# A change to a kernel

A Trainium2 kernel in raw Bass. Each change is traced through the code before it is run; then its result is given, and at the end why.

## The inputs

From the reference program:

~~~python
D_MODEL = 1024
BATCH = 1
SEQ = 512
DEPTH = 2
GRID_W = 64
CTX_LEN = 256
EPS = 1e-6
F32 = jnp.float32
HEAD_DIM = 64
GROUP_W = D_MODEL // 2
D_FF = 256 * ((8 * D_MODEL // 3 + 255) // 256)
N_MOD = 9
NA_HEADS = GROUP_W // HEAD_DIM
NA_WIN_R = 8
NA_WIN_C = 16
NA_QBLK = 16
NA_STRIP = NA_QBLK + NA_WIN_C
SSD_HEADS = GROUP_W // HEAD_DIM
SSD_P = HEAD_DIM
SSD_GROUPS = 2
SSD_STATE = 128
SSD_CONV = 4
SSD_CHUNK = 128
SSD_CONV_CH = GROUP_W + 2 * SSD_GROUPS * SSD_STATE
LRU_W = GROUP_W
LRU_BLOCKS = LRU_W // HEAD_DIM
LRU_BS = LRU_W // LRU_BLOCKS
LRU_CONV = 4
LRU_C = 8.0
DIFF_HEADS = GROUP_W // (2 * HEAD_DIM)
DIFF_QBLK = 128
ROPE_BASE = 10000.0
AB_SPLITS = (GROUP_W, GROUP_W, GROUP_W, GROUP_W, SSD_CONV_CH, 2 * SSD_HEADS)
AB_IN = sum(AB_SPLITS)
CD_SPLITS = (LRU_W, LRU_W, GROUP_W, GROUP_W, GROUP_W)
CD_IN = sum(CD_SPLITS)
kernel_name = 'hybrid_na_ssd_rglru_diffattn_prefix_dit'
~~~

The reference program's inputs, by name, type and shape:

~~~text
x: float32 [1, 512, 1024]
c: float32 [1, 1024]
ctx: float32 [1, 256, 1024]
c_ctx: float32 [1024]
w_mod: float32 [2, 1024, 9216]
b_mod: float32 [2, 9216]
norm_g: float32 [2, 3, 1024]
ffn_w1: float32 [2, 2, 1024, 2816]
ffn_w3: float32 [2, 2, 1024, 2816]
ffn_w2: float32 [2, 2, 2816, 1024]
ab_w_in: float32 [1, 1024, 3088]
ab_w_out: float32 [1, 1024, 1024]
na_q_g: float32 [1, 64]
na_k_g: float32 [1, 64]
na_rpb: float32 [1, 8, 15, 31]
ssd_conv_w: float32 [1, 4, 1024]
ssd_conv_b: float32 [1, 1024]
ssd_dt_bias: float32 [1, 2, 8]
ssd_a_log: float32 [1, 2, 8]
ssd_d: float32 [1, 8]
ssd_norm_g: float32 [1, 512]
cd_w_in: float32 [1, 1024, 2560]
cd_w_out: float32 [1, 1024, 1024]
lru_conv_w: float32 [1, 4, 512]
lru_conv_b: float32 [1, 512]
lru_wa: float32 [1, 2, 8, 64, 64]
lru_ba: float32 [1, 2, 512]
lru_wx: float32 [1, 2, 8, 64, 64]
lru_bx: float32 [1, 2, 512]
lru_lambda: float32 [1, 2, 512]
diff_q_g: float32 [1, 64]
diff_k_g: float32 [1, 64]
diff_lambda: float32 [1, 4, 64]
diff_subln_g: float32 [1, 128]
~~~

## The kernel

This version passes the check below. Parts that the changes do not touch are left out, as marked.

~~~python
from contextlib import ExitStack
import numpy as np
import concourse.bass as bass
import concourse.mybir as mybir
from concourse.alu_op_type import AluOpType as ALU
F32 = mybir.dt.float32
F32R = mybir.dt.float32r
ACT = mybir.ActivationFunctionType
AX = mybir.AxisListType
P = 128
D = 1024
NLAT, NCTX = 512, 256
# ... lines 13 to 55 left out
    PCOL[_name] = (_c, _c + _n)
    _c += _n
NPAR = _c
CCOL = {n: (i * P, (i + 1) * P) for i, n in enumerate(("ident", "ones", "blk", "trif", "trib", "swap"))}
NCON = 6 * P
def build(nc, dr):
    ctx = ExitStack()
    with ctx:
        arena0 = 2048
        def at(name, shape, word, dt=F32):
            return nc.alloc_sbuf_tensor_at(name, shape, dt, offset=arena0 + 4 * word)
        w = 0
        x = at("x", [P, KC, T], w); w += KC * T
        XH = w
        xh = at("xh", [P, KC, T], w, F32R); w += KC * T
        XL = w
        xl = at("xl", [P, KC, T], w, F32R); w += KC * T
        H = w
        hh = at("hh", [P, FH, T], w, F32R); w += FH * T
        hl = at("hl", [P, FH, T], w, F32R); w += FH * T
        MR = w
        mraw = at("mraw", [P, 3, D], w); w += 3 * D
        raw = [at(f"raw{s}", [P, FH * P], w + s * FH * P) for s in range(2)]; w += 2 * FH * P
        wh = [at(f"wh{s}", [P, FH * P], w + s * FH * P, F32R) for s in range(2)]; w += 2 * FH * P
        wl = [at(f"wl{s}", [P, FH * P], w + s * FH * P, F32R) for s in range(2)]; w += 2 * FH * P
        TB = w
        tmp = [at(f"tmp{s}", [P, T], w + s * T) for s in range(4)]; w += 4 * T + 32
        g1s, hf = tmp[0], tmp[1]
        vn = (tmp[0], tmp[1])
        yn = (tmp[2], tmp[3])
        SQ = w
        sq = [at(f"sq{s}", [P, T], w + s * T) for s in range(2)]; w += 2 * T
        ssq = at("ssq", [P, T], w); w += T
        rstd = at("rstd", [P, T], w); w += T
        con = at("con", [P, NCON], w); w += NCON
        par = at("par", [P, NPAR], w); w += (NPAR + 7) // 8 * 8
        M = at("M", [P, 2 * NMT, 2], w); w += 4 * NMT
        modA = at("modA", [P, 6, KC, 2], w); w += 6 * KC * 2
        modG = at("modG", [P, 6, KC, 2], w); w += 6 * KC * 2
        sc = at("sc", [P, KC, 2], w); w += 2 * KC
        blkr = at("blkr", [P, P], w, F32R); w += P
        eps = at("eps", [P, 1], w); w += 8
        FREE = w
        LIMIT = (229368 - arena0) // 4
        def cst(n):
            return con[:, CCOL[n][0]:CCOL[n][1]]
        def pr(n):
            return par[:, PCOL[n][0]:PCOL[n][1]]
        mini = [at(f"mini{j}", [P, D], XH + j * D) for j in range(2 * KC)]
        gmini = [at(f"gmini{s}", [P, 4, D], H + 4 * D + s * 8 * D) for s in range(2)]
        scb0 = at("scb0", [P, 2, D], MR)
        scb = at("scb", [P, 2, D], SQ)
        w = H
        kq = at("kq", [P, 8, T], w); w += 8 * T
        zs = at("zs", [P, 4, T], w); w += 4 * T
        cv = at("cv", [P, 8, T], w); w += 8 * T
        dtT = at("dtT", [16, T], H + 8 * T)
        VT0 = w
        vT = at("vT", [P, 4, T], w); w += 4 * T
        assert w <= MR + 3 * D
        ABX = w
        pad = [at(f"pad{s}", [P, 774], TB + s * 776) for s in range(2)]
        cb = [at(f"cb{s}", [P, 771], TB + (2 + s) * 776) for s in range(2)]
        sqh, sql = at("sqh", [P, T], TB + 2 * 776, F32R), at("sql", [P, T], TB + 3 * 776, F32R)
        vsa = at("vsa", [P, 6, 512], XH + 4 * T)
        vsb = at("vsb", [P, 4, 512], XL + 4 * T)
        nsS = [at(f"nsS{s}", [P, 512], VT0 + s * 512) for s in range(2)]
        nsP = [at(f"nsP{s}", [P, 512], VT0 + 1024 + s * 512) for s in range(2)]
        nsT = [at(f"nsT{s}", [P, 512], VT0 + 2048 + s * 512) for s in range(2)]
# ... lines 125 to 130 stand in the diff
        xst = at("xst", [P, NT, 512], H)
        bst = at("bst", [P, NT, 256], H + 3072)
        xw = [at(f"xw{s}", [P, 512], H + 4608 + s * 512) for s in range(2)]
        hm = at("hm", [P, 512], H + 5632)
        hsa = at("hsa", [P, 6, 512], XH + 4 * T)
        hsb = at("hsb", [P, 4, 512], XL + 4 * T)
        hst = [[hsa[:, s, :] for s in range(5)], [hsa[:, 5, :]] + [hsb[:, s, :] for s in range(4)]]
        gy = at("gy", [P, 4, T], VT0)
        SET = (TB, SQ)
        sL = [[at(f"sL{s}{d}", [P, 512], SET[s] + 512 * d) for d in range(2)] for s in range(2)]
        sE = [[at(f"sE{s}{d}", [P, 512], SET[s] + 1024 + 512 * d) for d in range(2)] for s in range(2)]
        xdt = [[at(f"xdt{s}{d}", [P, 256], SET[s] + 2048 + 256 * d) for d in range(2)] for s in range(2)]
        cbm = [[at(f"cbm{s}{d}", [P, 128], SET[s] + 2560 + 128 * d) for d in range(2)] for s in range(2)]
        sqg = [at(f"sqg{s}", [P, T], SQ + s * T) for s in range(2)]
        lng, rsg = at("lng", [P, T], TB), at("rsg", [P, T], TB + T)
        vg = [at(f"vg{s}", [P, T], TB + (2 + s) * T) for s in range(2)]
        w = H
        k2 = at("k2", [P, 4, T], w); w += 4 * T
        q2 = at("q2", [P, 4, NLAT], w); w += 4 * NLAT
        LR = w
        vT2 = at("vT2", [P, 4, T], w); w += 4 * T
        vtok = at("vtok", [P, NT, 512], w); w += NT * 512
        xc = at("xc", [P, 4, T], w); w += 4 * T
        gate = at("gate", [P, 4, NLAT], w); w += 4 * NLAT
        hsum = at("hsum", [P, 4, NLAT], w); w += 4 * NLAT
        rope = at("rope", [P, 2, NLAT], w); w += 2 * NLAT
        assert w <= MR + 3 * D
        lruw = at("lruw", [P, 16, P], SQ)
        lR, lA, lI, lX = ([at(f"{n}{d}", [P, T], (LR, XH + 4 * T)[d] + q * T) for d in range(2)]
                          for q, n in enumerate(("lR", "lA", "lI", "lX")))
        ATT = (TB, XL + 4 * T)
        pb = [[at(f"pb{q}{s}", [P, T], ATT[q] + s * T) for s in range(2)] for q in range(2)]
        wb = [at(f"wb{q}", [P, T], ATT[q] + 2 * T) for q in range(2)]
        wtb = [at(f"wtb{q}", [P, T], ATT[q] + 3 * T) for q in range(2)]
        ovb = [at(f"ovb{s}", [P, 512], TB + s * T) for s in range(2)]
        fw = [FREE]
        def small(name, shape, dt=F32):
            n = 1
            for s_ in shape[1:]:
                n *= s_
            t_ = at(name, shape, fw[0], dt)
            fw[0] += (n + 7) // 8 * 8
            assert fw[0] <= LIMIT, (name, fw[0], LIMIT)
            return t_
        assert FREE <= LIMIT
        wdt, wdh, wdl = small("wdt", [P, P]), small("wdh", [P, P], F32R), small("wdl", [P, P], F32R)
        TH = [P, NT, 16]
        dtu, dte, dts, dt2, dtp, dt, dA, ea = (small(n, TH) for n in ("dtu", "dte", "dts", "dt2", "dtp", "dt", "dA", "ea"))
        acs, tm, dend, cdec = (small(n, TH) for n in ("acs", "tm", "dend", "cdec"))
        qg8 = small("qg8", [P, 2])
        G = [ctx.enter_context(nc.psum_tensor(f"G{s}", [P, 1024], F32)) for s in range(2)]
        NP = ctx.enter_context(nc.psum_tensor("NP", [P, 1024], F32))
        B67 = ctx.enter_context(nc.psum_tensor("B67", [P, 1024], F32))
        B6, B7 = B67[:, 0:512], B67[:, 512:1024]
        def sem(name):
            return ctx.enter_context(nc.semaphore(name))
        par_landed, con_landed, x_landed, out_stored = sem("par_landed"), sem("con_landed"), sem("x_landed"), sem("out_stored")
        raw_landed = [sem("raw_landed0"), sem("raw_landed1")]
        hi_done, lo_done, mm_done = sem("hi_done"), sem("lo_done"), sem("mm_done")
        psum_free = [sem("psum_free0"), sem("psum_free1")]
        h_hi, h_ready = sem("h_hi"), sem("h_ready")
        mini_landed = [sem(f"mini_landed{q}") for q in range(len(MINI_GROUPS))]
        gmini_landed, gate_prep = sem("gmini_landed"), sem("gate_prep")
        mini_mm, mini_dot, mini_set = sem("mini_mm"), sem("mini_dot"), sem("mini_set")
        mod_landed = [sem(f"mod_landed{j}") for j in range(3)]
        mod_dot, mod_prod, mod_sum = sem("mod_dot"), sem("mod_prod"), sem("mod_sum")
        scb0_landed, scb0_ready, scb_landed, scb_ready = (sem("scb0_landed"), sem("scb0_ready"), sem("scb_landed"),
                                                          sem("scb_ready"))
        sc_ready, eps_set, prep_done = sem("sc_ready"), sem("eps_set"), sem("prep_done")
        sq_done, ssq_acc, norm_sum, norm_ln, rstd_ready = (sem("sq_done"), sem("ssq_acc"), sem("norm_sum"),
# ... lines 201 to 212 left out
        onq = [at(f"onq{s}", [P, 512], SQ + 2048 + 512 * s) for s in range(2)]
# ... lines 214 to 221 left out
        vt_done, vs_ready, s_done, nmax_ready, p_ready, pn_ready, tr_done, pt_ready, pv_done, inv_ready = (
            sem(n) for n in ("vt_done", "vs_ready", "s_done", "nmax_ready", "p_ready", "pn_ready", "tr_done", "pt_ready",
# ... lines 224 to 338 left out
        def _(pe):
# ... lines 340 to 343 left out
            def gemm_step(slot, k, nk, rh, rl, segs):
                W, L = wh[slot][:, k * P:(k + 1) * P], wl[slot][:, k * P:(k + 1) * P]
                if segs is HALVES:
                    def tokens(r, h):
                        return r[:, k, :].rearrange("p (j h t) -> p h j t", h=2, t=P)[:, h]
                    def bank(h):
                        return G[slot][:, 512 * h:512 * h + T // 2].rearrange("p (j t) -> p j t", t=P)
# ... lines 351 to 357 left out
                for a, b, _s in segs:
                    pe.matmul(G[slot][:, a:b], W, rh[:, k, a:b], start=(k == 0), stop=False)
                for a, b, _s in segs:
                    pe.matmul(G[slot][:, a:b], W, rl[:, k, a:b], start=False, stop=False)
                for a, b, _s in segs:
                    mm = pe.matmul(G[slot][:, a:b], L, rh[:, k, a:b], start=False, stop=(k == nk - 1))
# ... lines 364 to 380 left out
            def norm(n, segs, t=None):
                pe.wait_ge(ssq_acc, 7 * (n + 1))
                for a, b, _s in segs:
                    pe.matmul(NP[:, a:b], cst("ones"), ssq[:, a:b], start=True, stop=False)
                pe.wait_ge(sq_done, 8 * (n + 1))
                for a, b, _s in segs:
                    mm = pe.matmul(NP[:, a:b], cst("ones"), sq[1][:, a:b], start=False, stop=True)
                mm.then_inc(norm_sum, 1)
                if t is not None:
                    pe.wait_ge(psum_free[1], t // 2)
                    for _ in range(NWARM):
                        pe.matmul(G[1][:, 0:512], cst("ones"), con[:, 0:512], start=True, stop=True)
# ... lines 393 to 411 left out
            def ab_in_pe():
                b = AB
                for c in range(AB_IN_T):
                    if c == 0:
                        gemm_pair(b, xh, xl, HALVES, lambda k: pe.wait_ge(xn_ready, 8 + k + 1))
                    if c >= 2:
                        gemm(b + c, c % 2, (b + c) // 2, KC, xh, xl, SEGS if 8 <= c < 12 else HALVES)
                    i = c - 5
                    if 0 <= i < 8:
                        pe.wait_ge(sql_set, i + 1)
                        if i:
                            pe.wait_ge(kq_ln, i)
                        for a, e, _s in SEGS:
                            pe.matmul(NP[:, a:e], blkr[:], sqh[:, a:e], start=True, stop=False)
                            mm = pe.matmul(NP[:, a:e], blkr[:], sql[:, a:e], start=False, stop=True)
                        mm.then_inc(kq_sum, 1)
                    if c == 10:
                        pe.wait_ge(wdt_lo, 1)
                        for k in range(KC):
                            wk = slice(16 * k, 16 * k + 16)
                            for W, X in ((wdh, xh), (wdh, xl), (wdl, xh)):
                                for a, e, _s in SEGS:
                                    mm = pe.matmul(B67[0:16, a:e], W[:, wk], X[:, k, a:e], start=(k == 0 and X is xh and W is wdh),
                                                   stop=(k == KC - 1 and W is wdl))
                        mm.then_inc(dt_mm, 1)
                    if c == 11:
                        pe.wait_ge(dt_copied, 1)
                        for tt in range(NT):
                            mm = pe.transpose(B6[:, 16 * tt:16 * tt + 16], dtT[:, P * tt:P * tt + P], cst("ident")[0:16, 0:16])
                        mm.then_inc(dt_turned, 1)
            def na_pe():
                for s in range(2):
                    pe.wait_ge(psum_free[s], ABO // 2)
                pe.wait_ge(dt_abs, 1)
                for g in range(10):
                    if g >= 2:
                        pe.wait_ge(vs_ready, g - 1)
                    if g < 8:
                        pe.wait_ge(vst_ready, g + 1)
                    bank = (B6, B7)[g % 2]
                    for c in range(4):
                        src = (vst[g % 2][:, P * c:P * c + P] if g < 8
                               else vT[:, c, NLAT + P * (g - 8):NLAT + P * (g - 7)])
                        mm = pe.transpose(bank[:, P * c:P * c + P], src, cst("ident"))
                    mm.then_inc(vt_done, 1)
                def scores(p):
                    if 1 <= p < 17:
                        pe.wait_ge(nmax_ready, 2 * p)
                    if p >= 17:
                        pe.wait_ge(p_ready, 2 * p)
                    heads_ = []
                    for u in (2 * p, 2 * p + 1):
                        h = u % 8
                        hp = slice(64 * (h % 2), 64 * (h % 2) + 64)
                        heads_.append((G[0][:, 512 * (u % 2):512 * (u % 2) + 512], kq[hp, h // 2, :], kq[hp, 4 + h // 2, :]))
                    if p < 16:
                        n = p // 4
                        for bank, kk, qq in heads_:
                            pe.matmul(bank[:, 0:256].rearrange("p (r c) -> p r c", c=32), qq[:, P * n:P * n + P],
                                      strip(kk[:, 0:NLAT], 8, 32, STRIP0[n]), start=True, stop=True)
                        for bank, kk, qq in heads_:
                            pe.matmul(bank[:, 256:512], qq[:, P * n:P * n + P], kk[:, NLAT:T], start=True, stop=True
                                      ).then_inc(s_done, 1)
                    else:
                        for w_ in range(2):
                            for bank, kk, qq in heads_:
                                mm = pe.matmul(bank[:, 256 * w_:256 * w_ + 256], qq[:, NLAT + P * w_:NLAT + P * w_ + P],
                                               kk[:, NLAT:T], start=True, stop=True)
                                if w_ == 1:
                                    mm.then_inc(s_done, 1)
                def turn(u):
                    pe.wait_ge(pn_ready, u + 1)
# ... lines 484 to 491 stand in the diff
                    if p >= 2:
                        pe.wait_ge(na_cat, p - 1)
                    for c in range(4):
                        for u in (2 * p, 2 * p + 1):
                            h = u % 8
                            o = NP[64 * (h % 2):64 * (h % 2) + 64, 512 * (p % 2):512 * (p % 2) + 256]
                            if p < 16:
                                g, w_, first, last = (2 * (p // 4) + c if c < 2 else 6 + c), 0, c == 0, c == 3
                            else:
                                g, w_, first, last = 8 + c % 2, c // 2, c % 2 == 0, c % 2 == 1
                            mm = pe.matmul(o[:, P * w_:P * w_ + P], vtile(g)[:, 64 * h:64 * h + 64],
                                           nsT[u % 4][:, P * c:P * c + P], start=first, stop=last)
                    mm.then_inc(pv_done, 1)
                pe.wait_ge(kq_done, 8)
                for p in range(NPR + 2):
                    if p < NPR:
                        scores(p)
                    if 0 <= p - 1 < NPR:
                        turn(2 * p - 2)
                        turn(2 * p - 1)
                    if 0 <= p - 2 < NPR:
                        values(p - 2)
            def ssd_pe():
                pe.wait_ge(cv_ready, 8)
                for q in range(9):
                    if q < 2:
                        pe.wait_ge(vs_ready, 10)
                    else:
                        pe.wait_ge(tk_ready, q - 1)
                    for c in range(4):
                        tt = q if q < 6 else 2 * (q - 6) + c // 2
                        src = cv[:, c if q < 6 else 4 + c % 2, P * tt:P * tt + P]
                        mm = pe.transpose((B6, B7)[q % 2][:, P * c:P * c + P], src, cst("ident"))
                    mm.then_inc(tk_done, 1)
                pe.wait_ge(dt_set, 1)
                pe.wait_ge(na_cat, NPR)
                aout = NP[:, 0:96].rearrange("p (t c) -> p t c", c=16)
                pe.matmul(aout[:, :, 0:8], cst("trif"), dA[:, :, 0:8], start=True, stop=True)
                pe.matmul(aout[:, :, 8:16], cst("trib"), dA[:, :, 8:16], start=True, stop=True)
                pe.matmul(NP[:, 512:608], cst("ones"), dA[:].rearrange("p t c -> p (t c)"), start=True, stop=True
                          ).then_inc(acs_mm, 1)
                pe.wait_ge(tk_ready, 9)
                pe.wait_ge(pt_ready, NU)
                for s in range(5):
                    for d in range(2):
                        e = 2 * s + d
                        tt = (FWD_SEQ, BWD_SEQ)[d][s]
                        pe.wait_ge(xw_ready, e + 1)
                        if s:
                            pe.wait_ge(h_set, e - 1)
                        for g in range(2):
                            mm = pe.matmul(G[1][:, 512 * d + 256 * g:512 * d + 256 * g + 256],
                                           bst[:, tt, P * g:P * g + P], xw[e % 2][:, 256 * g:256 * g + 256],
                                           start=True, stop=True)
                        mm.then_inc(st_mm, 1)
                def prep_y(u):
                    tt, g, st = u // 2, u % 2, u % 2
                    if u < 2:
                        if u == 0:
                            pe.wait_ge(tk_ready, 9)
                            pe.wait_ge(p_ready, NU)
                        else:
                            pe.wait_ge(h_set, 10)
                    else:
                        pe.wait_ge(e_ready, 2 * (u - 1))
                        pe.wait_ge(cb_set, 2 * (u - 1))
                    tk = slice(P * tt, P * tt + P)
                    pe.matmul((B6, B7)[st][:, 0:P], cv[:, 4 + g, tk], cv[:, 6 + g, tk], start=True, stop=True)
                    for d in range(2):
                        for hh_ in range(4):
                            col = 8 * d + 4 * g + hh_
                            mm = pe.matmul(G[st][:, 512 * d + P * hh_:512 * d + P * hh_ + P],
                                           dA[:, tt, col:col + 1].to_broadcast([P, P]), cst(("trif", "trib")[d]),
                                           start=True, stop=True)
                    mm.then_inc(r_mm, 1)
                def y(u):
                    tt, g, st = u // 2, u % 2, u % 2
# ... lines 569 to 576 left out
                    for hh_ in range(4):
                        h = 4 * g + hh_
                        o = NP[64 * (h % 2):64 * (h % 2) + 64, 512 * (tt % 2) + P * (h // 2):512 * (tt % 2) + P * (h // 2) + P]
                        terms = [(xdt[st][d][:, 64 * hh_:64 * hh_ + 64], sL[st][d]) for d in range(2)]
                        for d in range(2):
                            pos = (FWD_SEQ, BWD_SEQ)[d].index(tt)
                            if pos:
                                terms.append((hst[d][pos - 1][:, 64 * h:64 * h + 64], sE[st][d]))
# ... lines 585 to 593 left out
                for c in range(4):
                    pe.wait_ge(gsq_done, c + 1)
                    for a, e, _s in SEGS:
                        mm = pe.matmul(NP[:, a:e], cst("ones"), sqg[c % 2][:, a:e], start=(c == 0), stop=(c == 3))
# ... lines 598 to 614 left out
            def cd_in_pe():
                for c in range(CD_IN_T):
# ... lines 617 to 620 left out
                    if 4 <= c < 7:
                        for tt in (2 * c - 8, 2 * c - 7):
# ... lines 623 to 627 left out
                            for q in range(4):
                                mm = pe.transpose((B6, B7)[tt % 2][:, P * q:P * q + P], vT2[:, q, P * tt:P * tt + P],
                                                  cst("ident"))
                            mm.then_inc(v2_done, 1)
                    i = c - 5
                    if 0 <= i < 8:
# ... lines 634 to 639 left out
                        else:
                            pe.wait_ge(kq_sq, 16 + 4 + i + 1)
                            mm = pe.matmul(NP[:, 0:NLAT], cst("blk"), sq[i % 2][:, 0:NLAT], start=True, stop=True)
                        mm.then_inc(kq_sum, 1)
                    i = c - 7
                    if 0 <= i < 8:
# ... lines 646 to 651 left out
                        pe.matmul((B6, B7)[i % 2], cst("swap"), src, start=True, stop=True).then_inc(rope_mm, 1)
            def cd_mid_pe():
# ... lines 654 to 657 left out
                def gates(p_):
# ... lines 659 to 662 left out
                    for d in range(2):
                        for g in range(2):
                            if d:
                                pe.wait_ge(gate_sig, 4 * p_ + 1 + g)
                            for a, e, _s in SEGS:
                                mm = pe.matmul(G[g][:, a:e], lruw[:, 8 * g + 4 * d + p_, :], xc[:, p_, a:e],
                                               start=True, stop=True)
                            mm.then_inc(gate_mm, 1)
                def scores(a):
                    qt, h = a // 4, a % 4
                    for s in range(2):
# ... lines 674 to 677 left out
                        hp = slice(64 * s, 64 * s + 64)
                        for b_, e, _s in SEGS:
                            mm = pe.matmul(G[s][:, b_:e], q2[hp, h, P * qt:P * qt + P], k2[hp, h, b_:e], start=True, stop=True)
                        mm.then_inc(s2_done, 1)
                def turn(a):
# ... lines 683 to 685 left out
                    for k in range(NT):
                        mm = pe.transpose(NP[:, P * k:P * k + P], wb[a % 2][:, P * k:P * k + P], cst("ident"))
# ... lines 688 to 707 left out
                for qt in range(4):
# ... lines 709 to 711 left out
                    for h in range(4):
                        mm = pe.transpose((B6, B7)[qt % 2][:, P * h:P * h + P], onq[qt][:, P * h:P * h + P], cst("ident"))
# ... lines 714 to 728 left out
            for j in PE_MINI:
# ... lines 730 to 733 left out
                for k in range(KC):
                    mm = pe.matmul(G[0][:, 2 * j:2 * j + 2], mini[j][:, k * P:(k + 1) * P], sc[:, k, :],
# ... lines 736 to 756 left out
        def _(act):
# ... lines 758 to 781 left out
            def up(b, hb, look, mods, ns):
                def pair(i, nk, late=None, late_more=True, now=None, more=True):
# ... lines 784 to 787 left out
                    up_out, up_in = (by_block(g1s[:, 0:T]), from_banks(G[0], 0, T)) if ns == T else (g1s[:, 0:ns], G[0][:, 0:ns])
# ... lines 789 to 844 left out
            def ab_in_act():
# ... lines 846 to 854 left out
                def silu_conv(i):
                    act.wait_ge(conv_done, i + 1)
                    for a, e, o in ((0, NLAT, 0), (NLAT, T, 3)):
                        ins = act.activation(cv[:, i, a:e], cb[i % 2][:, a + o:e + o], ACT.Silu,
                                             bias=pr("scb")[:, i:i + 1])
                    ins.then_inc(cv_ready, 1)
                for c in range(AB_IN_T):
# ... lines 862 to 867 left out
                    if 4 <= c < 12:
# ... lines 869 to 873 left out
                        if i == 0:
                            act.activation(blkr[:], cst("blk"), ACT.Copy)
# ... lines 876 to 882 left out
                    if 12 <= c < 20:
# ... lines 884 to 887 left out
                        act.activation(by_block(pad[i % 2][:, 2:2 + NLAT]), from_banks(G[s], 0, NLAT), ACT.Copy)
                        act.activation(by_block(pad[i % 2][:, 517:517 + NCTX]), from_banks(G[s], NLAT, T), ACT.Copy
# ... lines 890 to 897 left out
                    if c >= 20:
                        act.wait_ge(mm_done, t + 1)
                        act.activation(by_block(zs[:, c - 20, :]), from_banks(G[s], 0, T), ACT.Silu).then_inc(psum_free[s], 1)
            def na_act():
# ... lines 902 to 904 left out
                def expo(u):
                    act.wait_ge(nmax_ready, u + 1)
                    if u >= 2:
                        act.wait_ge(tr_done, u - 1)
                    st = nst[:, u % 4, :]
                    if u < 32:
                        act.activation(nsP[u % 2][:], nsS[u % 2][:], ACT.Exp, bias=st[:, 0:1], scale=-1.0, accum_out=st[:, 2:3]
                                       ).then_inc(p_ready, 1)
                    else:
                        for w_ in range(2):
                            r = slice(256 * w_, 256 * w_ + 256)
                            ins = act.activation(nsP[u % 2][:, r], G[0][:, 512 * (u % 2) + 256 * w_:512 * (u % 2) + 256 * w_ + 256],
                                                 ACT.Exp, bias=st[:, w_:w_ + 1], accum_out=st[:, 2 + w_:3 + w_])
                        ins.then_inc(p_ready, 1)
                def copy_pt(u):
                    act.wait_ge(tr_done, u + 1)
                    if u >= 4:
                        act.wait_ge(pv_done, u // 2 - 1)
                    act.activation(nsT[u % 4][:], G[1][:, 512 * (u % 2):512 * (u % 2) + 512], ACT.Copy).then_inc(pt_ready, 1)
# ... lines 924 to 934 left out
            def ssd_act():
# ... lines 936 to 942 left out
                for u in range(12):
                    st = u % 2
                    if u >= 2:
                        act.wait_ge(y_mm, u - 1)
                    for d in range(2):
                        act.wait_ge(d_ready, 8 * u + 4 * (d + 1))
                        act.activation(sE[st][d][:], G[st][:, 512 * d:512 * d + 512], ACT.Exp).then_inc(e_ready, 1)
                    for d in range(2):
                        act.activation(sL[st][d][:], sL[st][d][:], ACT.Exp).then_inc(l_ready, 1)
# ... lines 952 to 964 left out
            def cd_in_act():
# ... lines 966 to 973 left out
                def add_bias(i):
                    act.wait_ge(conv_done, 8 + i + 1)
                    for a, e, o in ((0, NLAT, 0), (NLAT, T, 3)):
                        ins = act.activation(xc[:, i, a:e], cb[i % 2][:, a + o:e + o], ACT.Identity,
                                             bias=pr("lcb")[:, i:i + 1])
                    ins.then_inc(cv_ready, 1)
                for c in range(CD_IN_T):
# ... lines 981 to 1008 left out
                    if 12 <= c < 16:
# ... lines 1010 to 1013 left out
                        act.activation(by_block(pad[i % 2][:, 2:2 + NLAT]), from_banks(G[s], 0, NLAT), ACT.Copy)
                        act.activation(by_block(pad[i % 2][:, 517:517 + NCTX]), from_banks(G[s], NLAT, T), ACT.Copy
# ... lines 1016 to 1020 left out
                    if c >= 16:
                        act.wait_ge(mm_done, t + 1)
                        act.activation(gate[:, c - 16, :], G[s][:, 0:NLAT], ACT.Gelu_apprx_tanh).then_inc(psum_free[s], 1)
            def cd_mid_act():
                act.wait_ge(coef_set, 1)
                def gates(p_):
                    for d in range(2):
                        for g, (dst, bias) in enumerate(((lR, "lba"), (lI, "lbx"))):
# ... lines 1029 to 1031 left out
                            act.activation(dst[d][:], G[g][:, 0:T], ACT.Sigmoid, bias=pr(bias)[:, 4 * d + p_:4 * d + p_ + 1]
# ... lines 1033 to 1047 left out
                def att(a):
                    if a < NA2:
                        for s in range(2):
# ... lines 1051 to 1053 left out
                            act.activation(pb[a % 2][s][:], G[s][:, 0:T], ACT.Exp, bias=st2[:, a % 4, s:s + 1],
# ... lines 1055 to 1118 left out
        def _(dve):
            chained = [0]
            def chain(ins):
                chained[0] += 1
                ins.then_inc(dve_chain, 1)
# ... lines 1124 to 1138 left out
            def bias_mods(n):
                c = slice((n // 3) * NMT + 3 * KC * (n % 3), (n // 3) * NMT + 3 * KC * (n % 3) + 3 * KC)
                chain(dve.tensor_tensor(M[:, c, :], M[:, c, :], pr("bmod")[:, c].unsqueeze(2).to_broadcast([P, 3 * KC, 2]),
                                        ALU.add))
            def up(b, hb, look, mods, ns):
                def pair(i, nk):
# ... lines 1145 to 1152 left out
                    if ns == T:
                        dve.tensor_tensor(by_block(hf[:, 0:T]), by_block(g1s[:, 0:T]), from_banks(G[1], 0, T), ALU.mult
                                          ).then_inc(psum_free[1], 1)
                    else:
                        dve.tensor_tensor(hf[:, 0:ns], g1s[:, 0:ns], G[1][:, 0:ns], ALU.mult).then_inc(psum_free[1], 1)
# ... lines 1158 to 1172 left out
            def down(d, look, same, n, segs):
                for i in range(DOWN // 2):
                    for s in range(2):
                        t = d + 2 * i + s
                        dve.wait_ge(mm_done, t + 1)
                        for a, b, c in segs:
                            j = 2 * i + s
                            if segs is SEGS and c == 0:
                                for h in range(2):
                                    xv = by_block(x[:, j, a:b])[:, :, h]
                                    dve.scalar_tensor_tensor(xv, from_banks(G[s], a, b)[:, :, h], modG[:, n, j, c:c + 1], xv,
                                                             ALU.mult, ALU.add)
                            elif segs is SEGS:
                                xv = by_block(x[:, j, a:b])[:, 0]
                                ins = dve.scalar_tensor_tensor(xv, from_banks(G[s], a, b)[:, 0], modG[:, n, j, c:c + 1], xv,
                                                               ALU.mult, ALU.add)
                            else:
                                ins = dve.scalar_tensor_tensor(x[:, j, a:b], G[s][:, a:b], modG[:, n, j, c:c + 1],
                                                               x[:, j, a:b], ALU.mult, ALU.add)
                        ins.then_inc(psum_free[s], 1)
# ... lines 1193 to 1228 left out
            def norm(n, segs):
# ... lines 1230 to 1237 left out
                for j in range(KC):
# ... lines 1239 to 1242 left out
                    for a, b, c in segs:
                        ins = dve.tensor_scalar(yn[j % 2][:, a:b], vn[j % 2][:, a:b], modA[:, n, j, c:c + 1],
                                                M[:, c0 + j, c:c + 1], ALU.mult, ALU.add)
                    ins.then_inc(aff_done, 1)
# ... lines 1247 to 1263 left out
            def ab_in_dve():
# ... lines 1265 to 1271 left out
                def conv(i):
# ... lines 1273 to 1277 left out
                    for k in range(4):
                        tap = pr("scw")[:, 4 * i + k:4 * i + k + 1]
                        if k == 0:
                            ins = dve.tensor_scalar(dst[:], src[:, 0:771], tap, None, ALU.mult)
                        else:
                            ins = dve.scalar_tensor_tensor(dst[:], src[:, k:k + 771], tap, dst[:], ALU.mult, ALU.add)
                        if k < 3:
                            ins.then_inc(conv_tap, 1)
                            dve.wait_ge(conv_tap, 3 * i + k + 1)
                    ins.then_inc(conv_done, 1)
                for c in range(AB_IN_T):
                    t, s = AB + c, c % 2
                    if c == 11:
                        dve.wait_ge(dt_mm, 1)
                        dve.tensor_copy(dtT[:], B67[0:16, 0:T]).then_inc(dt_copied, 1)
                    if 5 <= c < 13:
                        i = c - 5
                        dve.wait_ge(kq_sq, 2 * i + 2)
                        dve.tensor_tensor(sql[:], sq[i % 2][:], sqh[:].bitcast(F32), ALU.subtract).then_inc(sql_set, 1)
                    if c < 12:
                        dve.wait_ge(mm_done, t + 1)
                        dst = vT[:, c, :] if c < 4 else kq[:, c - 4, :]
                        if c < 8:
                            dve.tensor_copy(by_block(dst), from_banks(G[s], 0, T)).then_inc(psum_free[s], 1)
                        else:
                            dve.tensor_copy(dst[:, 0:NLAT].rearrange("p (n r c) -> p n r c", n=4, c=16),
                                            G[s][:, 0:NLAT].rearrange("p (r n c) -> p n r c", n=4, c=16))
                            dve.tensor_copy(dst[:, NLAT:T], G[s][:, NLAT:T]).then_inc(psum_free[s], 1)
                    split_lo(t + 2, s, KC)
                    if c == 3:
                        dve.wait_ge(wdt_hi, 1)
                        dve.tensor_tensor(wdl[:], wdt[:], wdh[:].bitcast(F32), ALU.subtract).then_inc(wdt_lo, 1)
                    if c == 4:
                        for s_ in range(2):
                            ins = dve.memset(pad[s_][:], 0.0)
                        ins.then_inc(pad_zero, 1)
                    if 5 <= c < 13:
                        kq_norm(c - 5)
                    if c == 12:
                        dve.wait_ge(dt_turned, 1)
                        bias = pr("dtb").unsqueeze(1).to_broadcast([P, NT, 16])
                        chain(dve.tensor_tensor(dt2[:], B6[:, 0:96].rearrange("p (t c) -> p t c", c=16), bias, ALU.add))
                        chain(dve.tensor_scalar(dtp[:], dt2[:], -1.0, None, ALU.mult))
                        dve.tensor_tensor(dtu[:], dt2[:], dtp[:], ALU.max).then_inc(dt_abs, 1)
                        chain(dve.tensor_scalar(dt[:], dt2[:], 0.0, None, ALU.max))
                    if 12 <= c < 20:
                        conv(c - 12)
                    if c == 20:
                        dve.wait_ge(dt_exp, 2)
                        log1p_exp(dte[:], dtu[:], dts[:], dt2[:], dtp[:])
                        chain(dve.scalar_tensor_tensor(dt[:], dtp[:], 2.0, dt[:], ALU.mult, ALU.add))
                        ab_ = ea[:, 0, :].unsqueeze(1).to_broadcast([P, NT, 16])
                        dve.scalar_tensor_tensor(dA[:], dt[:], -1.0, ab_, ALU.mult, ALU.mult).then_inc(dt_set, 1)
            def na_dve():
                dve.wait_ge(cv_ready, 8)
                for s in range(2):
                    dve.memset(bm[s][:, 256:512], 0.0).then_inc(bm_zero, 1)
                dve.wait_ge(bm_zero, 2)
                for g in range(8):
                    if g >= 2:
                        dve.wait_ge(vt_done, g - 1)
                    dve.tensor_copy(vst[g % 2][:].rearrange("p (c r w) -> p c r w", c=4, w=32),
                                    vT[:, :, 256 * (g % 2):256 * (g % 2) + 256].rearrange("p c (r w) -> p c r w", w=GRID_W)[
                                        :, :, :, STRIP0[g // 2]:STRIP0[g // 2] + 32]).then_inc(vst_ready, 1)
                def biased_max(u):
                    dve.wait_ge(s_done, u + 1)
                    st, bank = nst[:, u % 4, :], G[0][:, 512 * (u % 2):512 * (u % 2) + 512]
                    if u == 0:
                        dve.wait_ge(vs_ready, 10)
                    if u < 32:
                        dve.wait_ge(bm_ready, u + 1)
                        if u >= 2:
                            dve.wait_ge(p_ready, u - 1)
                        dve.tensor_tensor_reduce(nsS[u % 2][:], bank, bm[u % 2][:], -1.0, 3e38, ALU.add, ALU.min, st[:, 0:1]
                                                 ).then_inc(nmax_ready, 1)
                    else:
                        dve.tensor_reduce(st[:, 0:2], bank.rearrange("p (w k) -> p w k", w=2), AX.X, ALU.max, negate=True
                                          ).then_inc(nmax_ready, 1)
                def normalise(u):
                    st = nst[:, u % 4, :]
                    nw = 1 if u < 32 else 2
# ... lines 1359 to 1367 stand in the diff
                    dve.tensor_tensor(cat_view(xl, p), out_bank(p), cat_view(xh, p).bitcast(F32), ALU.subtract
                                      ).then_inc(na_cat, 1)
                for p in range(NPR + 3):
                    for s in range(2):
                        if p < NPR:
                            biased_max(2 * p + s)
                        if 0 <= 2 * p - 1 + s < NU:
                            normalise(2 * p - 1 + s)
                    if 0 <= p - 3 < NPR:
                        out_lo(p - 3)
            def ssd_dve():
                dve.wait_ge(acs_mm, 1)
                chain(dve.tensor_copy(acs[:].rearrange("p t c -> p (t c)"), NP[:, 0:96]))
                dve.tensor_tensor(tm[:].rearrange("p t c -> p (t c)"), NP[:, 512:608], acs[:].rearrange("p t c -> p (t c)"),
                                  ALU.subtract).then_inc(tm_set, 1)
                dve.wait_ge(dend_set, 2)
                dve.tensor_tensor(dend[:], dend[:], dt[:], ALU.mult).then_inc(dw_set, 1)
                for s in range(5):
                    for d in range(2):
                        e = 2 * s + d
                        tt = (FWD_SEQ, BWD_SEQ)[d][s]
                        if s:
                            if e > 2:
                                dve.wait_ge(h_set, e)
                            dve.wait_ge(h_set, e - 1)
                            dve.tensor_tensor(hm[:].rearrange("p (h q) -> p h q", q=64),
                                              hst[d][s - 1].rearrange("p (h q) -> p h q", q=64),
                                              heads(cdec[:, tt, 8 * d:8 * d + 8], 8, 64), ALU.mult).then_inc(hm_set, 1)
                            dve.wait_ge(hm_set, e - 1)
                        dve.wait_ge(st_mm, e + 1)
                        bank = G[1][:, 512 * d:512 * d + 512]
                        if s:
                            dve.tensor_tensor(hst[d][s], hm[:], bank, ALU.add).then_inc(h_set, 1)
                        else:
                            dve.tensor_copy(hst[d][s], bank).then_inc(h_set, 1)
                def decays(u):
                    tt, g, st = u // 2, u % 2, u % 2
                    dve.wait_ge(r_mm, u + 1)
                    if u >= 2:
                        dve.wait_ge(y_mm, u - 1)
                    for d in range(2):
                        dve.tensor_tensor(cbm[st][d][:], (B6, B7)[st][:, 0:P], cst(("trif", "trib")[d]), ALU.mult
                                          ).then_inc(cb_set, 1)
                    for d in range(2):
                        for hh_ in range(4):
                            col = 8 * d + 4 * g + hh_
                            r = slice(P * hh_, P * hh_ + P)
                            dve.tensor_scalar(sL[st][d][:, r], G[st][:, 512 * d + P * hh_:512 * d + P * hh_ + P],
                                              acs[:, tt, col:col + 1], 0.0, ALU.subtract, ALU.min).then_inc(d_ready, 1)
                def weights(u):
                    tt, g, st = u // 2, u % 2, u % 2
                    v3 = lambda ap: ap.rearrange("p (h i) -> p h i", h=4)
                    dve.wait_ge(cb_set, 2 * (u + 1))
                    for d in range(2):
                        dve.wait_ge(l_ready, 2 * u + d + 1)
                        dve.tensor_tensor(v3(sL[st][d][:]), v3(sL[st][d][:]),
                                          cbm[st][d][:].unsqueeze(1).to_broadcast([P, 4, P]), ALU.mult).then_inc(m_ready, 1)
                def read_y(tt):
                    dve.wait_ge(y_mm, 2 * tt + 2)
                    for c in range(4):
                        ins = dve.scalar_tensor_tensor(gy[:, c, P * tt:P * tt + P], cv[:, c, P * tt:P * tt + P],
                                                       pr("ssdd")[:, c:c + 1],
                                                       NP[:, 512 * (tt % 2) + P * c:512 * (tt % 2) + P * c + P],
                                                       ALU.mult, ALU.add)
                    ins.then_inc(y_read, 1)
                decays(0)
                for u in range(12):
                    weights(u)
                    if u + 1 < 12:
# ... lines 1437 to 1450 left out
            def cd_in_dve():
# ... lines 1452 to 1475 left out
                def conv(i):
# ... lines 1477 to 1481 left out
                    for k in range(4):
                        tap = pr("lcw")[:, 4 * i + k:4 * i + k + 1]
                        if k == 0:
                            ins = dve.tensor_scalar(dst[:], src[:, 0:771], tap, None, ALU.mult)
                        else:
                            ins = dve.scalar_tensor_tensor(dst[:], src[:, k:k + 771], tap, dst[:], ALU.mult, ALU.add)
                        if k < 3:
                            ins.then_inc(conv_tap, 1)
                            dve.wait_ge(conv_tap, 24 + 3 * i + k + 1)
                    ins.then_inc(conv_done, 1)
                for c in range(CD_IN_T):
# ... lines 1493 to 1497 left out
                    if c < 12:
                        dve.wait_ge(mm_done, t + 1)
                        if c < 8:
                            dve.tensor_copy(by_block(vT2[:, c, :] if c < 4 else k2[:, c - 4, :]), from_banks(G[s], 0, T)
                                            ).then_inc(psum_free[s], 1)
                        else:
                            dve.tensor_copy(q2[:, c - 8, :], G[s][:, 0:NLAT]).then_inc(psum_free[s], 1)
# ... lines 1505 to 1515 left out
                    if c == 4:
                        for s_ in range(2):
                            ins = dve.memset(pad[s_][:], 0.0)
                        ins.then_inc(pad_zero, 1)
# ... lines 1520 to 1525 left out
            def cd_mid_dve():
# ... lines 1527 to 1558 left out
                def att(a):
# ... lines 1560 to 1564 left out
                    if a < NA2:
                        for s in range(2):
                            dve.wait_ge(s2_done, 2 * a + s + 1)
                            dve.tensor_reduce(st2[:, a % 4, s:s + 1], G[s][:, 0:T], AX.X, ALU.max, negate=True
                                              ).then_inc(max2_ready, 1)
                    if 1 <= a <= NA2:
                        b = a - 1
                        st = st2[:, b % 4, :]
# ... lines 1573 to 1575 left out
                        dve.reciprocal(st[:, 4:6], st[:, 2:4]).then_inc(inv_ready, 1)
                        dve.wait_ge(inv_ready, NU + 2 * b + 1)
                        dve.scalar_tensor_tensor(st[:, 6:7], st[:, 5:6], dl[:, 5:6], st[:, 2:3], ALU.mult, ALU.mult
# ... lines 1579 to 1582 left out
                        dve.scalar_tensor_tensor(wb[b % 2][:], pb[b % 2][1][:], st[:, 6:7], pb[b % 2][0][:], ALU.mult, ALU.add
# ... lines 1584 to 1625 left out
            pairs = G[0][:, 0:4 * KC].rearrange("p (t s) -> p t s", s=2)
            for js, src in ((slice(1, 14, 2), pairs), (slice(0, 15, 2), M), (slice(15, 16), M)):
# ... lines 1628 to 1655 left out
        def _(pool):
# ... lines 1657 to 1678 left out
            def ab_pool():
# ... lines 1680 to 1700 left out
                def gate(tt):
                    pool.wait_ge(y_read, tt + 1)
                    tk = slice(P * tt, P * tt + P)
                    pool.tensor_tensor(gy[:, :, tk], gy[:, :, tk], zs[:, :, tk], ALU.mult).then_inc(gz_done, 1)
                for u in range(12):
                    tt, g, st = u // 2, u % 2, u % 2
# ... lines 1707 to 1710 left out
                    for d in range(2):
                        pool.tensor_tensor(xdt[st][d][:].rearrange("p (h q) -> p h q", q=64),
# ... lines 1713 to 1715 left out
                    for d in range(2):
                        pool.wait_ge(e_ready, 2 * u + d + 1)
                        v = sE[st][d][:].rearrange("p (h i) -> p h i", h=4)
# ... lines 1719 to 1755 left out
def host_arrays(a):
    f = np.float32
    def tiles(w_, cols=None):
        k, n = w_.shape
        return np.ascontiguousarray(w_.reshape(k // P, P, n // P, P).transpose(2, 1, 0, 3)).reshape(n // P, P, k)
# ... lines 1761 to 1815 left out
    con = {"ident": np.eye(P, dtype=f), "ones": np.ones((P, P), f),
# ... lines 1817 to 1844 left out
~~~

## The check

Each version is built for the chip and then run in the instruction-level simulator with its race detector on. The run must end, and the outputs must be finite and agree with the reference within bounds. A version can fail by a data race, a semaphore race, a deadlock, NaN or inf, wrong values, a read of memory that it has not written, or a refusal by the build. The simulator fills memory that was never written with NaN and refuses most reads of bytes that still belong to an earlier tile. The race detector takes semaphore waits and drains, with what follows from them, as order. Queue order serves between TensorE's matmuls and transposes, except in the row-tile case below; on another engine it does not order a compute instruction's write after an earlier compute instruction's read, whatever the distance. It also counts as data races, when nothing orders them, two engines on one PSUM bank and 32-partition quadrant, reads included; two matmuls from different row tiles of one tiling mode into one bank and quadrant; and two Pool instructions in which different Q7 cores both read or both write the same 16 partitions, the cores being counted from each operand's start partition. A wait on an engine's compute instruction covers its earlier compute instructions. Most reads of SBUF or PSUM bytes last written under another tensor's name are refused, padding included.

## Change 1, to the kernel above

~~~diff
--- before.py
+++ after.py
@@ -125,6 +125,7 @@
         nsT += [at(f"nsT{s + 2}", [P, 512], TB + 1792 + s * 512) for s in range(2)]
         rb = at("rb", [P, 8, RPB_RUN], SQ)
         bm = [at(f"bm{s}", [P, 512], TB + s * 512) for s in range(2)]
+        ndiag = [at(f"ndiag{s}", [P, 2 * P], SQ + 2304 + 2 * P * s) for s in range(2)]
         namask = at("namask", [P, 3, 256], TB + 1024)
         vst = [at(f"vst{s}", [P, 512], ABX + s * 512) for s in range(2)]
         nst = at("nst", [P, 4, 8], TB + 2816)
@@ -484,8 +485,9 @@
                     if u >= 2:
                         pe.wait_ge(pt_ready, u - 1)
                     for c in range(4):
-                        mm = pe.transpose(G[1][:, 512 * (u % 2) + P * c:512 * (u % 2) + P * c + P],
-                                          nsP[u % 2][:, P * c:P * c + P], cst("ident"))
+                        w_ = 0 if u < 32 else c // 2
+                        mm = pe.matmul(G[1][:, 512 * (u % 2) + P * c:512 * (u % 2) + P * c + P],
+                                       nsP[u % 2][:, P * c:P * c + P], ndiag[u % 2][:, P * w_:P * w_ + P], start=True, stop=True)
                     mm.then_inc(tr_done, 1)
                 def values(p):
                     pe.wait_ge(pt_ready, 2 * p + 2)
@@ -1359,9 +1361,11 @@
                     dve.wait_ge(p_ready, u + 1)
                     dve.reciprocal(st[:, 4:4 + nw], st[:, 2:2 + nw]).then_inc(inv_ready, 1)
                     dve.wait_ge(inv_ready, u + 1)
+                    if u >= 2:
+                        dve.wait_ge(tr_done, u - 1)
                     for w_ in range(nw):
-                        r = slice(0, 512) if nw == 1 else slice(256 * w_, 256 * w_ + 256)
-                        ins = dve.tensor_scalar(nsP[u % 2][:, r], nsP[u % 2][:, r], st[:, 4 + w_:5 + w_], None, ALU.mult)
+                        ins = dve.tensor_scalar(ndiag[u % 2][:, P * w_:P * w_ + P], cst("ident"), st[:, 4 + w_:5 + w_], None,
+                                                ALU.mult)
                     ins.then_inc(pn_ready, 1)
                 def out_lo(p):
                     dve.wait_ge(cat_hi, p + 1)
~~~

### Trace

1. Hunks.
 - Layout: adds `ndiag0`/`ndiag1`, `[P, 256]` fp32, at `SQ+2304` and `SQ+2560`.
 - PE `turn(u)`: four transposes of `nsP[u%2]` into `G[1]` become fp32 matmuls with `ndiag[u%2]` as the moving operand.
 - DVE `normalise(u)`: stops scaling `nsP` in place, writes `ndiag` from `cst("ident")` and `st[:, 4+w_]`, and adds `tr_done >= u-1` from u=2.

2. Arithmetic. For chunk c the stationary operand is `nsP[q, 128c+k]` and the moving operand is diagonal D[q,q'] = ident·inv[q]. `lhsT.T @ rhs` gives out[k,q'] = nsP[q',k]·inv[q'], which is the old transpose of the scaled tile. The shape is 128×128 into 128 columns, both operands are fp32 SBUF, and the output is PSUM. Off-diagonal terms are 0 times an exponential; `Exp` is taken after the row maximum is subtracted, so those terms are finite and contribute zero.

3. Which half of `ndiag`? For u=0 and u=17, nw=1: DVE writes columns 0:128, and `w_ = 0` in PE reads only them. For u=32 and u=39, nw=2: DVE writes 0:128 with `st[4]` and 128:256 with `st[5]`. PE takes half 0 for c=0,1 and half 1 for c=2,3. The old slices `256*w_` covered the same chunks, so no unwritten half is read.

4. Accumulation. Each of the four matmuls has `start=True, stop=True` on its own 128 columns. The start flag clears written-bits over the whole bank, not data (the Trainium skill's PSUM page), and no group is left open there, so earlier chunks survive. Scores, with 64-partition row tiles, go to `G[0]`, not to `G[1]`.

5. Is `nsP` still ordered from ACT to PE without DVE touching it? `turn(u)` waits `pn_ready >= u+1`; that increment follows DVE's `p_ready >= u+1`, posted on the last `Exp` of unit u. At u=32 the second of two activations posts it, covering the first. In reverse, `expo(u)` waits `tr_done >= u-1`, posted by the last matmul of `turn(u-2)`. For u=2 that is 1, meaning turn(0) finished. Both directions hold.

6. `ndiag` reuse. Writing unit 2 into slot 0 needs turn(0) done: `tr_done >= 1`. For u=39 the value is 38, meaning turn(37) done, same slot 1. PE's read follows `pn_ready`, on the last of the one or two writes. The DVE write-after-write also runs through PE's wait on `pn_ready`.

7. Can the added wait close a cycle? DVE already waits `p_ready >= u+1`, and `expo(u)` could not issue before `tr_done >= u-1`. The new condition is therefore already met when reached. At u=39 it asks for 38 out of 40 increments. It cannot block.

8. Scalars. `reciprocal` writes `st[4:4+nw]` and `inv_ready` is waited on before the read, so the stale same-engine read is avoided. Reuse at u+4 follows p_ready(u+5), which follows tr_done(u+3), which follows PE's wait on the older `pn_ready`. The DVE operation has one SBUF tensor, a `[P,1]` scalar and an fp32 output, which is legal. `con` is only read, and DVE has already waited on PE work that uses it.

9. Earlier owner of the bytes. T=768, so `sq` is 0:1536, `ssq` 1536:2304 and `rstd` 2304:3072 past SQ. `ndiag` occupies 2304:2816, inside `rstd`. Before ndiag(0), DVE passes `p_ready` (ACT, itself behind a later DVE increment), `bm_ready` and `s_done`, so the norm phase's accesses are ordered first. `con` starts at 3072 and is not reached.

10. `rb` starts at SQ with 8·RPB_RUN words; overlap needs RPB_RUN above 288. The constant is in the omitted lines. A contiguous run over 8 rows at pitch 31, with 32 strip columns and 16 of shift, would be about 7·31+48 = 265, or 2120 words. That is an inference; no printed line shows a clash.

11. Later owners. `xdt[1][1]` is at SQ+2304 and `cbm[1]` at SQ+2560:2816. DVE writes `cbm[1]` after `r_mm >= 2`, a PE instruction behind every turn. `xdt[1]` is written by Pool at u=1; its direct waits are omitted. However, Pool's u=0 write of `xdt[0]` at TB+2048:2560 already lands on `nsT[2]`/`nsT[3]` (TB+1792:2816), which PE reads in values(19), after turn(39). The order that the passing kernel needs there also covers `ndiag`. Later `rstd` and `onq` uses are rewritten much further on.

12. Weighing. No certain fault stands. The riskiest access is the DVE write of `ndiag[u%2]` over PE's previous read, closed by `dve.wait_ge(tr_done, u - 1)`; next is the unseen extent of `rb`. The forecast is a pass.

Verdict before the run: it passes the check (chance of passing: 85 in 100).

### Result

The version passed the check. It also gave the right result on a Trainium2 chip.

## Why change 1 passed

A near version failed with a data race:

~~~text
RaceCondition: Single-core race (core 0)
WRITE(nsT2_116) without proper synchronization with prior op WRITE(ndiag1_122) which is DVE instruction #450, but this WRITE is only synchronized with DVE instructions through #448.
Prior Instruction I-11032 : DVE TensorScalarPtr wait:S[tr_done]>=2 out=[dt.float32@ndiag1_122_set:[[256, 128], [1, 128]]] in=[dt.float32@con_69_set:[[768, 128], [1, 128]], dt.float32@nst_126_set+28:[[32, 128], [1, 1]]] op0=AluOpType.mult reverse0=False op1=AluOpType.bypass reverse1=False apply_transpose=False is_tensor_scalar_addr=False is_scalar_tensor_tensor=False is_tensor_tensor_scan=False negate_second_output=False  update:S[pn_ready]++1
[cut]
~~~

From that version to this one:

~~~diff
--- before.py
+++ after.py
@@ -126,5 +126,5 @@
         rb = at("rb", [P, 8, RPB_RUN], SQ)
         bm = [at(f"bm{s}", [P, 512], TB + s * 512) for s in range(2)]
-        ndiag = [at(f"ndiag{s}", [P, 2 * P], TB + 1792 + 2 * P * s) for s in range(2)]
+        ndiag = [at(f"ndiag{s}", [P, 2 * P], SQ + 2304 + 2 * P * s) for s in range(2)]
         namask = at("namask", [P, 3, 256], TB + 1024)
         vst = [at(f"vst{s}", [P, 512], ABX + s * 512) for s in range(2)]
~~~

The place of `ndiag` decides it. The near version put it at `TB + 1792 + 2 * P * s`, so `ndiag1` was TB+2048:2304, inside `nsT[2]` (TB+1792:2304). The message names `WRITE(nsT2_116)` against the DVE write of `ndiag1_122` that waits `S[tr_done]>=2`, which is u=3. ACT's `copy_pt(2)` waits only `tr_done` 3, so turn(2) and, through `pn_ready` 3, DVE up to `normalise(2)`; `expo(4)`, ahead of it on ACT, waits `nmax_ready` 5, so ACT knows DVE through `biased_max(4)`, #448. Nothing orders `normalise(3)` before it; the message gives that as #448 against #450.

`ndiag` at `SQ + 2304 + 2 * P * s` covers SQ+2304:2816, beyond every `nsT` tile (TB ends at SQ = TB+3104) and below `con` at SQ+3072. Its remaining accesses are its own: DVE writes, then `pn_ready`, then PE reads; the next write of the slot waits `dve.wait_ge(tr_done, u - 1)`. `expo(u)` has the same wait before `p_ready`, so the order holds by two routes. Afterwards `cbm[1]` is written behind `r_mm`.

The rule, from the check and the message, is that tiles sharing bytes need waits or drains, with what follows from them, between a write and another engine's access, here between writers on different engines. The values hold because the matmul with `nsP` stationary and a diagonal of inverses moving gives the transpose of the scaled tile.

The trace in hindsight. The forecast was right. Steps 5, 6 and 9 decided it: `nsP` stays ordered without the in-place scaling, each `ndiag` slot is rewritten behind turn(u-2), and the bytes lie in old `rstd` space. Recounting gives `tr_done` 38 at u=39, `ndiag` SQ+2304:2816, `xdt[1][1]` at SQ+2304 and `nsT[2]` at TB+1792. Step 10 guessed `RPB_RUN`, which is left out; the pass shows no harmful clash with `rb`. Steps 9 and 11 leaned on left-out waits for the norm phase and for Pool's `xdt`; the pass settles both in the simulator.

To carry over. When a new scratch tile is laid over an existing arena, list every tile live in the same phase whose bytes it covers, and check that each foreign writer is ordered after the new tile's latest write and the reads of it, and the new tile's writer after the foreign tile's accesses, not just after the writes its own data needs.
